# A change to a kernel

A Trainium2 kernel in raw Bass. Each change is traced through the code before it is run; then its result is given, and at the end why.

## The inputs

From the reference program:

~~~python
D_MODEL = 1024
BATCH = 1
SEQ = 256
DEPTH = 1
D_MIX = D_MODEL
ATT_HEADS = 8
ATT_HEAD_DIM = 64
ATT_WIDTH = ATT_HEADS * ATT_HEAD_DIM
DILATED_PATTERNS = ((128, 1), (512, 4), (2048, 16))
Q_BLOCK = 128
ROPE_THETA = 10000.0
GLA_HEADS = 4
GLA_KEY_DIM = 64
GLA_VAL_DIM = 128
GLA_KEY_WIDTH = GLA_HEADS * GLA_KEY_DIM
GLA_VAL_WIDTH = GLA_HEADS * GLA_VAL_DIM
GLA_GATE_RANK = 16
GLA_GATE_NORMALIZER = 16.0
GLA_CHUNK = 64
IN_SPLITS = (ATT_WIDTH, ATT_WIDTH, ATT_WIDTH, GLA_KEY_WIDTH, GLA_KEY_WIDTH,
             GLA_VAL_WIDTH, GLA_VAL_WIDTH, GLA_GATE_RANK)
D_IN = sum(IN_SPLITS)
N_EXPERTS = 32
TOP_K = 4
D_FF = D_MODEL
SWIGLU_LIMIT = 7.0
SWIGLU_ALPHA = 1.702
MOE_BLOCK = 128
NORM_EPS = 1e-6
N_MOD = 6
DN_HEADS = 4
DN_HEAD_DIM = 128
DN_WIDTH = DN_HEADS * DN_HEAD_DIM
DN_CONV = 4
DN_CHUNK = 64
MB_HEADS = 8
MB_HEAD_DIM = 64
MB_WIDTH = MB_HEADS * MB_HEAD_DIM
MB_BLOCK = 256
MB_TOPK = 3
MB_QCHUNK = 32
N_BRANCH = 2
DEPTH_3 = 2
CHUNK = 64
HGRN_BLOCK = 16
A_DK = 128
def setup_inputs(seed=0):
    out = dict(first_inputs(seed))
    for name, value in second_inputs(seed + 1).items():
        if name != "x":
            out[name + "_2"] = value
    for name, value in third_inputs(seed + 2).items():
        if name != "x":
            out[name + "_3"] = value
    return out
def setup_inputs(seed=0):
    import zlib
    import numpy as np
    out = dict(_drawn_inputs(seed))
    spreads = {}
    factors = {'b_gate': 2.745,
     'router_b': 2.98,
     'b_gate_up': 7.382,
     'b_down': 8.0,
     'g_post_ffn': 3.481,
     'g_pre_2': 5.869,
     'g_post_2': 8.0,
     'dn_norm_g_2': 8.0,
     'norm_mix_g_3': 6.987,
     'norm_ffn_g_3': 7.462,
     'hgrn_norm_g_3': 8.0,
     'odd_conv_b_3': 200.0,
     'odd_norm_g_3': 200.0,
     'ffn_conv_b_3': 8.0,
     'final_g_3': 21.263,
     'odd_conv_w_3': 3.844}
    for name, (base, spread) in spreads.items():
        noise = np.random.default_rng([zlib.crc32(name.encode()), seed]).standard_normal(out[name].shape)
        drawn = base * np.exp(spread * noise) if base else spread * noise
        out[name] = jnp.asarray(drawn.astype(out[name].dtype))
    for name, factor in factors.items():
        out[name] = (out[name] * factor).astype(out[name].dtype)
    return out
~~~

## The kernel

This version passes the check below. Parts that the changes do not touch are left out, as marked.

~~~python
from contextlib import ExitStack
import numpy as np
import concourse.bass as bass
from concourse import mybir
ALU = mybir.AluOpType
ACT = mybir.ActivationFunctionType
F32 = mybir.dt.float32
U32 = mybir.dt.uint32
I32 = mybir.dt.int32
AX = mybir.AxisListType
ADD, SUB, MUL, MAX, MIN = ALU.add, ALU.subtract, ALU.mult, ALU.max, ALU.min
D = 1024
EPS = 1e-6
NEG = -1e30
# ... lines 15 to 21 stand in the diff
    same = (p // 64) == (f // 64)
    c = {}
    c["ident"] = p == f
    c["ones"] = np.ones((128, 128))
    c["U64"] = (p <= f) & same
    c["SU64"] = (p < f) & same
    c["UF"] = p <= f
    c["LF"] = p >= f
    c["SU"] = p < f
    c["B64"] = same
    c["NM"] = np.where(p < f, 0.0, NEG)
    for L in (1, 2, 4, 8, 16, 32, 64):
        c[f"H{L}"] = (p // (2 * L) == f // (2 * L)) & (p % (2 * L) < L) & (f % (2 * L) >= L)
    k = np.arange(256)[None, :]
    for t in (0, 1):
        d = (t * 128 + p) - k
# ... lines 38 to 49 left out
    c["iota"] = np.broadcast_to(np.arange(128)[None, :], (128, 128))
    t = np.arange(256)[None, :]
    c["R64"] = np.broadcast_to((t % 64 != 0), (128, 256))
    c["R128"] = np.broadcast_to((t % 128 != 0), (128, 256))
    at, cols, n = {}, [], 0
    for name, v in c.items():
        v = np.ascontiguousarray(v, dtype=np.float32)
        at[name] = (n, n + v.shape[1])
        n += v.shape[1]
        cols.append(v)
    return at, np.concatenate(cols, axis=1)
# ... lines 61 to 69 left out
def flat(x, out):
    if x is None:
        return out
    if isinstance(x, tuple):
        out.append(x)
    else:
        for y in x:
            flat(y, out)
    return out
class Queue:
    def __init__(self, sem, chain):
        self.sem, self.n, self.ops, self.pend, self.chain = sem, 0, [], [], chain
    @property
    def last(self):
        return (self.sem, self.n)
    def do(self, fn, after=None, sig=True):
        waits = flat(after, list(self.pend))
        if self.chain and self.n:
            waits.append(self.last)
        self.pend = []
        if sig:
            self.n += 1
        self.ops.append((waits, fn, (self.sem, 1) if sig else None))
        return self.last if sig else None
    def dma(self, out, in_, sem, after=None):
        waits = flat(after, list(self.pend))
        self.pend = []
        self.ops.append((waits, lambda e: e.dma_start(out, in_), (sem, 16)))
    def raw(self, fn):
        self.ops.append((None, fn, None))
    def emit(self, eng):
        seen = {}
        outer = None
        for waits, fn, inc in self.ops:
            if waits is None:
                outer = fn(eng, seen, outer)
                continue
            for sem, val in waits:
                if seen.get(sem.name, 0) < val:
                    eng.wait_ge(sem, val)
                    seen[sem.name] = val
# ... lines 111 to 113 left out
    def tt(self, out, a, b, op, after=None):
        return self.do(lambda e: e.tensor_tensor(out, a, b, op), after)
    def ts(self, out, a, s1, op0, s2=None, op1=None, after=None):
        if op1 is None:
            return self.do(lambda e: e.tensor_scalar(out, a, s1, None, op0), after)
        return self.do(lambda e: e.tensor_scalar(out, a, s1, s2, op0, op1), after)
    def stt(self, out, a, s, b, op0, op1, after=None):
        return self.do(lambda e: e.scalar_tensor_tensor(out=out, in0=a, scalar=s, in1=b, op0=op0, op1=op1), after)
    def ttr(self, out, a, b, op0, op1, init, acc, after=None):
        return self.do(lambda e: e.tensor_tensor_reduce(out, a, b, 1.0, init, op0, op1, acc), after)
    def cp(self, out, a, after=None):
        return self.do(lambda e: e.tensor_copy(out, a), after)
    def red(self, out, a, op, after=None):
        return self.do(lambda e: e.tensor_reduce(out, a, AX.X, op), after)
    def rec(self, out, a, after=None):
        return self.do(lambda e: e.reciprocal(out, a), after)
    def scan(self, out, a, b, init, op0, op1, after=None):
        return self.do(lambda e: e.tensor_tensor_scan(out, a, b, init, op0, op1), after)
    def cpred(self, out, mask, data, after=None):
        return self.do(lambda e: e.copy_predicated(out, mask, data), after)
    def mset(self, out, v, after=None):
        return self.do(lambda e: e.memset(out, v), after)
    def act(self, out, a, func, bias=None, scale=None, acc=None, after=None):
        kw = {}
        if bias is not None:
            kw["bias"] = bias
        if scale is not None:
            kw["scale"] = scale
        if acc is not None:
            kw["accum_out"] = acc
        return self.do(lambda e: e.activation(out, a, func, **kw), after)
    def mm(self, out, lhsT, rhs, start, stop, after=None, sig=False):
        return self.do(lambda e: e.matmul(out, lhsT, rhs, start=start, stop=stop, skip_group_check=True), after, sig)
    def mms(self, out, pairs, after=None, sig=True, start=True, stop=True):
        n = len(pairs)
        tok = None
        for i, (a, b) in enumerate(pairs):
            tok = self.mm(out, a, b, start and i == 0, stop and i == n - 1, after if i == 0 else None,
                          sig and i == n - 1)
        return tok
    def tr(self, out, in_, ident, after=None, sig=False):
        return self.do(lambda e: e.transpose(out, in_, ident), after, sig)
class Banks:
    def __init__(self, ps):
        self.ps, self.k, self.free = ps, 0, [None] * 8
# ... lines 159 to 164 left out
        self.banks, self.i, self.ap, self.free = banks, i, ap, free
    def done(self, *toks):
        self.banks.free[self.i] = list(toks)
class Loads:
    def __init__(self, sem):
        self.sem, self.n = sem, 0
    def go(self, q, out, in_, after=None):
        q.dma(out, in_, self.sem, after)
        self.n += 16
    @property
    def tok(self):
        return (self.sem, self.n)
class Weights:
    def __init__(self, q, tiles, sems):
        self.q, self.tiles, self.sems = q, tiles, sems
        self.k, self.uses = 0, [0] * len(tiles)
        self.free = [None] * len(tiles)
    def load(self, src, kc, n):
# ... lines 183 to 186 left out
        self.q.dma(ap, src, self.sems[i], self.free[i])
        self.uses[i] += 1
        self.free[i] = None
        return Tile(self, i, ap, (self.sems[i], 16 * self.uses[i]))
class Tile:
    def __init__(self, ring, i, ap, tok):
        self.ring, self.i, self.ap, self.tok = ring, i, ap, tok
    def done(self, *toks):
        self.ring.free[self.i] = list(toks)
def build(nc, T, out, parts="123", flip=False):
    at, _ = const_table()
# ... lines 198 to 203 left out
    with ctx:
        def sem(name):
            return ctx.enter_context(nc.semaphore(name))
        nsb = [0]
        def sb(name, shape, dt=F32, c=None):
            nsb[0] += 1
            return (c or ctx).enter_context(nc.sbuf_tensor(f"{name}_{nsb[0]}", shape, dt))
        PE, AC, VE, PO, SP = (
            Queue(sem(f"s_{x}"), x in ("act", "dve", "pool")) for x in ("pe", "act", "dve", "pool", "sp"))
        ps = ctx.enter_context(nc.psum_tensor("ps", [128, 8, 512], F32))
        B = Banks(ps)
        NS = 4
        SLOT = 8 * 520
        ring = Weights(SP, [sb(f"w{i}", [128, SLOT]) for i in range(NS)], [sem(f"s_w{i}") for i in range(NS)])
# ... lines 218 to 223 left out
        MOD = sb("MOD", [128, 14, 8])
        GR = sb("GR", [128, 5, D])
        AC2 = sb("AC2", [128, 4, 512])
# ... lines 227 to 229 left out
        def C(name, a=0, b=None):
            lo, hi = at[name]
            return CT[:, lo + a:(hi if b is None else lo + b)]
        def V(name, j=0, k=1):
            return VT[:, vat[name] + j:vat[name] + j + k]
        ident = C("ident")
        ones = C("ones")
        def barrier():
            toks = [q.last for q in (PE, AC, VE, PO) if q.n]
            for q in (PE, AC, VE, PO):
                q.pend = q.pend + toks
        nsem = [0]
        def loads(name):
            nsem[0] += 1
            return Loads(sem(f"s_l{nsem[0]}_{name}"))
        with ExitStack() as ph:
            VR = sb("VR", [128, NV, 128], c=ph)
            lc = loads("const")
            lc.go(AC, CT[:, :], T["consts"])
            lc.go(AC, SEL[:, :], T["sel"])
            lx = loads("x")
            lx.go(AC, X[:, :, :], T["x"].rearrange("a (t p) d -> p (a t) d", p=128))
            lv = loads("vecs")
            VR0 = VE.mset(VR[:, NV - 1, :], 0.0)
            for name, r in VECS:
                a = T[name]
                names = " ".join(f"a{i}" for i in range(len(a.shape)))
                src = a.rearrange(f"{names} -> ({names})").rearrange("(r q) -> r q", q=128)
                done = 0
                while done < r:
                    g = vat[name] + done
                    k = min(r - done, 128 - g % 128)
                    lv.go(AC, VR[g % 128:g % 128 + k, g // 128, :], src[done:done + k, :],
# ... lines 263 to 266 left out
            for i in range(NV):
                b = b0 if i < 4 else b1
                PE.tr(b.ap[:, (i % 4) * 128:(i % 4) * 128 + 128], VR[:, i, :], ident,
                      [lc.tok, lv.tok, VR0], sig=True)
            t0 = VE.cp(VT[:, 0:512], b0.ap, PE.last)
            t1 = VE.cp(VT[:, 512:NV * 128], b1.ap[:, 0:NV * 128 - 512], PE.last)
# ... lines 273 to 275 left out
        barrier()
        accfree = [None, None]
        nacc = [0]
        def ada_acc(src, c0, ccol):
            i = nacc[0] % 2
            nacc[0] += 1
            w = ring.load(src[:, c0:c0 + 512].rearrange("(k p) n -> p k n", p=128), 8, 512)
            toks = [None, None]
            for k in range(8):
                acc = AC2[:, 2 * i + k % 2, :]
                if k < 2:
                    toks[k] = VE.ts(acc, w.ap[:, k, :], CS[:, ccol + k:ccol + k + 1], MUL,
                                    after=[w.tok, accfree[i]])
                else:
                    toks[k % 2] = VE.stt(acc, w.ap[:, k, :], CS[:, ccol + k:ccol + k + 1], acc, MUL, ADD,
                                         after=[toks[k % 2]])
            w.done(toks[1])
            return i, toks
        class AdaCols:
            def __init__(self, src, c0, ccol, bias, g, slot):
                self.a = (src, c0, ccol, bias, g, slot)
                self.j = 0
                self.tok = None
            def step(self):
                src, c0, ccol, bias, g, slot = self.a
                j = self.j
                if j == 0:
# ... lines 303 to 312 stand in the diff
                if j < 2:
                    t = VE.tt(o, b.ap[:, 0:4], bv, ADD, PE.last)
                    b.done(t)
                else:
                    t = VE.stt(o, b.ap[:, 0:4], 1.0, bv, ADD, ADD, PE.last)
                    b.done(t)
                    t = VE.tt(o, o, VT[:, g + 4 * (j - 2):g + 4 * (j - 2) + 4], MUL, t)
                self.toks.append(t)
                self.j += 1
                if self.j == 4:
                    self.tok = self.toks
                    return True
                return False
        rowfree = [None]
        gbfree = [None]
        class AdaRow:
            def __init__(self, src, c0, ccol, bias, gpost, slot, after=None):
                self.a = (src, c0, ccol, bias, gpost, slot)
                self.j = 0
                self.after = after
            def step(self):
                src, c0, ccol, bias, gpost, slot = self.a
                if self.j == 0:
                    self.l = loads("row")
                    self.l.go(PO, ROW[0:1, :], bias, rowfree[0])
                    if gpost is not None:
                        self.l.go(PO, GB[:, :], gpost.broadcast_to([128, D]), gbfree[0])
                    self.toks = []
# ... lines 341 to 348 stand in the diff
                o = GR[:, slot, 512 * j:512 * j + 512]
                if gpost is not None:
                    t = VE.tt(o, b.ap, GB[:, 512 * j:512 * j + 512], MUL, [t, self.l.tok, self.after])
                    gbfree[0] = t
                else:
                    t = VE.cp(o, b.ap, [t, self.after])
                b.done(t)
                self.toks.append(t)
                self.j += 1
                if self.j == 2:
                    self.tok = self.toks
                    return True
                return False
        def rstd(ins, n, width, scratch, dst, after):
            for i in range(n):
                t = AC.act(scratch, ins(i), ACT.Square, acc=st[:, 32 + i:33 + i], after=[after])
            t = AC.act(st[:, 40:40 + n], st[:, 32:32 + n], ACT.Sqrt, bias=EPSC[:, :], scale=1.0 / width, after=t)
            return VE.rec(dst, st[:, 40:40 + n], t)
        def to_features(src, dst, scale, shift, after, ncols=8):
            toks = []
            for k in range(0, ncols, 2):
                b = B.take()
                m = min(2, ncols - k)
                for j in range(m):
                    for t in range(2):
                        tp = PE.tr(b.ap[:, j * 256 + t * 128:j * 256 + t * 128 + 128], src(t, k + j), ident,
                                   [after, b.free], sig=(j == m - 1 and t == 1))
                fr = []
                for j in range(m):
                    o, i_ = dst[:, k + j, :], b.ap[:, j * 256:j * 256 + 256]
                    s_, b_ = scale(k + j), shift(k + j)
                    dve = (k // 2) % 2
                    if s_ is None:
                        fr.append(VE.cp(o, i_, tp) if dve else AC.act(o, i_, ACT.Copy, after=tp))
                    elif b_ is None:
                        fr.append(VE.ts(o, i_, s_, MUL, after=tp) if dve else
                                  AC.act(o, i_, ACT.Copy, scale=s_, after=tp))
                    elif dve:
                        fr.append(VE.ts(o, i_, s_, MUL, b_, ADD, tp))
                    else:
                        fr.append(AC.act(o, i_, ACT.Identity, bias=b_, scale=s_, after=tp))
                b.done(*fr)
                toks += fr
            return toks
        def norm_mod(XN, HT, slot, modtok, after):
            t = rstd(lambda i: X[:, i, :], 2, D, XN[:, 0, :], st[:, 0:2], after)
            a = VE.ts(XN[:, 0, :], X[:, 0, :], st[:, 0:1], MUL, after=t)
            b = VE.ts(XN[:, 1, :], X[:, 1, :], st[:, 1:2], MUL)
            return to_features(lambda t_, k: XN[:, t_, k * 128:(k + 1) * 128], HT,
                               lambda k: MOD[:, 2 * slot + 1, k:k + 1], lambda k: MOD[:, 2 * slot, k:k + 1],
                               [a, b, modtok])
        def wtile(src, c0, n, r0=0, rows=1024):
            return ring.load(src[r0:r0 + rows, c0:c0 + n].rearrange("(k p) n -> p k n", p=128), rows // 128, n)
        def feat(w, c, m, HT, b, col, after):
            kc = w.ap.shape[1]
            return PE.mms(b.ap[0:m, col:col + 256], [(w.ap[:, k, c:c + m], HT[:, k, :]) for k in range(kc)],
                          [w.tok, b.free, after])
        def toks_(w, c, n, HT, t, b, col, after, start=True, stop=True, k0=0):
            kc = w.ap.shape[1]
            return PE.mms(b.ap[:, col:col + n],
                          [(HT[:, k0 + k, t * 128:(t + 1) * 128], w.ap[:, k, c:c + n]) for k in range(kc)],
                          [w.tok, b.free, after], start=start, stop=stop)
        def feats(w, ntile, HT, after, put):
            for j in range(0, ntile, 2):
                b = B.take()
                fr = []
                for i in range(min(2, ntile - j)):
                    tp = feat(w, (j + i) * 128, 128, HT, b, i * 256, after)
                for i in range(min(2, ntile - j)):
                    fr.append(put(j + i, b.ap[:, i * 256:i * 256 + 256], tp))
                b.done(*fr)
            w.done(tp)
        def bytoks(w, c, n, HT, after, put, done=True):
# ... lines 422 to 446 left out
        def softmax_attn(ph, qT, kT, v, mask, O, after):
# ... lines 448 to 451 left out
            for t in range(2):
# ... lines 453 to 474 left out
                for h in range(0, 8, 2):
                    b = B.take()
                    for i in range(2):
                        et = AC.act(SB[:, h + i, c0:c0 + nk], SB[:, h + i, c0:c0 + nk], ACT.Exp,
                                    bias=mx[:, t, h + i:h + i + 1], acc=mx[:, 2 + t, h + i:h + i + 1], after=nt)
# ... lines 480 to 506 left out
        pending = []
        def background(n=1):
            for _ in range(n):
                if pending and pending[0].step():
                    pending.pop(0)
        def first():
# ... lines 513 to 517 left out
            with ExitStack() as ph:
                XN = sb("XN", [128, 2, D], c=ph)
# ... lines 520 to 525 left out
                def rope(w, dst, cn, sn):
                    toks = []
# ... lines 528 to 554 left out
                bb = sb("bb", [128, 2, 256], c=ph)
# ... lines 556 to 576 left out
                fr = [VE.ts(la[:, j, :], b.ap[:, j * 256:j * 256 + 256], V("b_gate", j), ADD, after=tp) for j in range(2)]
# ... lines 578 to 583 left out
                for j in range(2):
                    a2 = VE.scan(bb[:, j, :], C("R64"), la[:, j, :], 0.0, MUL, ADD, a)
# ... lines 586 to 592 left out
                x1 = AC.act(qdf, bbf, ACT.Exp, scale=1.0 / 16, after=a2)
                x2 = AC.act(kif, bbf, ACT.Exp, scale=-1.0 / 16, after=a2)
                x3 = VE.tt(ke[:, :, :].rearrange("p a (n c) -> p (a n) c", c=64),
# ... lines 596 to 598 left out
                x1 = VE.tt(qdf, qdf, qgf, MUL, [x1, AC.last])
                x2 = VE.tt(kif, kif, kgf, MUL, x2)
# ... lines 601 to 604 left out
                barrier()
# ... lines 606 to 614 left out
                AT = sb("AT", [128, 8, 128], c=ph)
# ... lines 616 to 630 left out
                S = sb("S", [128, 4, 2, 128], c=ph)
# ... lines 632 to 651 left out
                for t in range(2):
                    bs = [B.take(), B.take()]
                    for par in range(2):
                        for j in range(2):
                            hd = 2 * j + par
                            o = bs[par].ap[:, j * 128:j * 128 + 128]
                            PE.mm(o, AT[:, t * 4 + hd, :], vg[:, t, hd * 128:hd * 128 + 128], True, False,
# ... lines 659 to 665 left out
                    G = XN[:, t, 0:512]
                    for par in range(2):
                        a = VE.cp(G.rearrange("p (j a d) -> p j a d", j=2, a=2)[:, :, par, :],
                                  bs[par].ap[:, 0:256].rearrange("p (j d) -> p j d", j=2), tp)
                        bs[par].done(a)
                    g = Bank(B, 0, G, None)
# ... lines 672 to 676 left out
                gr = AdaRow(wm, 2048, 0, T["b_mod"][:, 2048:3072], T["g_post_mix"], 0)
                while not gr.step():
                    pass
                Y = XN
                out_proj([(T["w_out"][0], 0, 8)], OT, tf,
                         lambda t, half, p, tp: AC.act(Y[:, t, half * 512:half * 512 + 512], p, ACT.Copy, after=tp))
                post_norm(Y, 0, AC.last, O[:, 0, :], gr.tok)
            barrier()
# ... lines 685 to 688 left out
        def moe(m2):
            wgu, wd = T["w_gate_up"][0], T["w_down"][0]
            ph = ExitStack()
            with ph:
                XN = sb("XN2", [128, 2, D], c=ph)
# ... lines 694 to 698 left out
                lr.go(PO, RW[:, :, :], T["router_w"][0].rearrange("(k p) e -> p k e", p=128))
                lr.go(PO, RB[:, :], T["router_b"].broadcast_to([128, 32]))
                lr.go(PO, BD[:, :], T["b_down"][0])
                h = norm_mod(XN, HT, 1, m2.tok, None)
                lg = sb("lg", [128, 2, 32], c=ph)
                G = sb("G", [128, 2, 32], c=ph)
                rk = sb("rk", [128, 2, 32], c=ph)
# ... lines 706 to 709 left out
                one32 = C("ones", 0, 32)
                for t in range(2):
                    b = B.take()
                    tp = PE.mms(b.ap[:, 0:32], [(HT[:, k, t * 128:t * 128 + 128], RW[:, k, :]) for k in range(8)],
                                [h, lr.tok, b.free])
                    a = VE.tt(lg[:, t, :], b.ap[:, 0:32], RB[:, :], ADD, [tp, lr.tok, VE.last])
                    b.done(a)
                    a = VE.do(lambda e, t=t: e.max(m8[:, t, :], lg[:, t, :]), a)
                    gt, eq, cs, x = (w4[:, i, :] for i in range(4))
                    a1 = VE.ts(gt, lg[:, t, :], m8[:, t, 3:4], ALU.is_gt, after=a)
                    a2 = VE.ts(eq, lg[:, t, :], m8[:, t, 3:4], ALU.is_equal)
                    VE.red(c4[:, t, 0:1], gt, ADD, a1)
                    a3 = VE.scan(cs, one32, eq, 0.0, MUL, ADD, a2)
                    a3 = VE.ts(x, cs, c4[:, t, 0:1], ADD, 4.5, ALU.is_lt, a3)
                    a3 = VE.tt(x, x, eq, MUL, a3)
                    a3 = VE.tt(sl[:, t, :], x, gt, ADD, a3)
                    n1 = VE.ts(c4[:, t, 1:2], m8[:, t, 0:1], -1.0, MUL)
                    e1 = AC.act(x, lg[:, t, :], ACT.Exp, bias=c4[:, t, 1:2], after=[a3, n1])
                    a3 = VE.ttr(G[:, t, :], x, sl[:, t, :], MUL, ADD, 0.0, c4[:, t, 2:3], e1)
                    a3 = VE.rec(c4[:, t, 3:4], c4[:, t, 2:3], a3)
# ... lines 730 to 737 stand in the diff
                tp = PE.mms(b.ap[:, 64:96], [(ones, sl[:, 0, :]), (ones, sl[:, 1, :])])
                for t in range(2):
# ... lines 740 to 749 stand in the diff
                for t in range(2):
                    tp = PE.tr(b.ap[0:32, t * 128:t * 128 + 128], G[:, t, :], ident, [tG, b.free], sig=True)
                a = VE.cp(GT[:, :], b.ap[0:32, 0:256], tp)
                b.done(a)
                ta = None
                for t in range(2):
                    for hf in range(2):
                        b = B.take()
                        tp = PE.mm(b.ap, GT[:, t * 128:t * 128 + 128], BD[:, hf * 512:hf * 512 + 512], True, True,
                                   [a, b.free, lr.tok], sig=True)
# ... lines 760 to 791 stand in the diff
                        for j in range(4):
                            f = (k + j) * 128
# ... lines 794 to 908 stand in the diff
            return ap.unsqueeze(1).broadcast_to([128, n, ap.shape[1]])
        def ex(ap, n):
            return ap.unsqueeze(2).broadcast_to([128, ap.shape[1], n])
        def heads(ap, n):
            return ap.rearrange("p (h d) -> p h d", h=n)
        def second():
            wi = T["w_in_2"][0]
            with ExitStack() as ph:
                XN = sb("XN3", [128, 2, D], c=ph)
                HT = sb("HT3", [128, 8, 256], c=ph)
                O = sb("O3", [128, 2, D], c=ph)
                h = norm_mod(XN, HT, 2, mods[2].tok, None)
                zd = sb("zd", [128, 2, 512], c=ph)
                CO = sb("CO", [128, 12, 256], c=ph)
                BG = sb("BG", [128, 2, 8], c=ph)
                AD = sb("AD", [128, 8], c=ph)
                zm = sb("zm", [128, 2, 512], c=ph)
                ld = loads("decay")
                ld.go(PO, AD[:, 0:4], T["a_log_2"].broadcast_to([128, 4]))
                ld.go(PO, AD[:, 4:8], T["dt_bias_2"].broadcast_to([128, 4]))
# ... lines 929 to 936 left out
                for g in range(3):
                    i = g % 2
                    cw = []
                    def put(j, p, tp, i=i):
                        return AC.act(CI[:, i, j, 3:259], p, ACT.Copy, after=[tp, ct[i], z])
                    feats(wtile(wi, 512 * g, 512), 4, HT, h, put)
                    a = AC.last
                    for j in range(4):
                        f = 4 * g + j
                        VE.ts(CO[:, f, :], CI[:, i, j, 0:256], V("conv_w_2", f), MUL, after=a)
                        for k in range(1, 4):
                            ct[i] = VE.stt(CO[:, f, :], CI[:, i, j, k:k + 256], V("conv_w_2", 12 * k + f),
# ... lines 949 to 951 left out
                w = wtile(wi, 1536, 520)
# ... lines 953 to 958 left out
                a = VE.cp(bg, b.ap[:, 0:16].rearrange("p (t c) -> p t c", t=2), tp)
                b.done(a)
                sp = st[:, 0:8].rearrange("p (t c) -> p t c", t=2)
                a1 = AC.act(BG[:, :, 0:4], BG[:, :, 0:4], ACT.Sigmoid, after=a)
                a2 = VE.tt(BG[:, :, 4:8], BG[:, :, 4:8], AD[:, 4:8].unsqueeze(1).broadcast_to([128, 2, 4]), ADD, ld.tok)
                a2 = AC.act(sp, BG[:, :, 4:8], ACT.Abs, after=a2)
                a2 = AC.act(sp, sp, ACT.Exp, scale=-1.0)
                a2 = AC.act(sp, sp, ACT.Ln, bias=1.0)
                a3 = AC.act(AD[:, 0:4], AD[:, 0:4], ACT.Exp, after=ld.tok)
                a2 = VE.stt(BG[:, :, 4:8], BG[:, :, 4:8], 0.0, sp, MAX, ADD, [a2, a3])
                a2 = VE.stt(BG[:, :, 4:8], BG[:, :, 4:8], -1.0, AD[:, 0:4].unsqueeze(1).broadcast_to([128, 2, 4]), MUL, MUL)
                tbg = [a1, a2]
                feats(wtile(wi, 2056, 512), 4, HT, h, lambda j, p, tp: AC.act(qm[:, j, :], p, ACT.Copy, scale=0.125, after=tp))
                feats(wtile(wi, 2568, 512), 4, HT, h, lambda j, p, tp: AC.act(km[:, j, :], p, ACT.Copy, after=tp))
                bytoks(wtile(wi, 3080, 512), 0, 512, HT, h, lambda t, p, tp: AC.act(vm[:, t, :], p, ACT.Copy, after=tp))
                bytoks(wtile(wi, 3592, 512), 0, 512, HT, h, lambda t, p, tp: AC.act(zm[:, t, :], p, ACT.Silu, after=tp))
                cb.close()
                barrier()
                with ExitStack() as pa:
                    to = softmax_attn(pa, qm, km, vm, lambda t: C(f"CB{t}"), lambda t: O[:, t, 512:1024], [AC.last])
# ... lines 979 to 981 left out
                barrier()
# ... lines 983 to 997 left out
                GC = sb("GC", [128, 2, 4, 4], c=pd)
# ... lines 999 to 1003 left out
                for t in range(2):
                    a = VE.cp(GC[:, t, 0, :], b.ap[:, 8 * t:8 * t + 4], tp)
                    a2 = VE.tt(GC[:, t, 2, :], b.ap[:, 8 * t + 4:8 * t + 8], GC[:, t, 0, :], SUB, a)
# ... lines 1007 to 1062 left out
                for L in (2, 4, 8, 16, 32):
                    for t in range(2):
# ... lines 1065 to 1071 left out
                        ty = AC.act(p["Y"][:, :], b.ap, ACT.Copy, after=tp)
# ... lines 1073 to 1132 left out
                barrier()
# ... lines 1134 to 1153 left out
                Y = XN
# ... lines 1155 to 1157 left out
            barrier()
# ... lines 1159 to 1165 left out
        def ffn(layer, slot, grslot, modtok, growtok):
            w_in, w_out = T["ffn_w_in_3"][layer], T["ffn_w_out_3"][layer]
            with ExitStack() as ph:
                XN = sb(f"XF{layer}", [128, 2, D], c=ph)
# ... lines 1170 to 1174 left out
                hold = [None, None]
# ... lines 1176 to 1192 left out
                ta = AC.last
# ... lines 1194 to 1199 left out
            barrier()
        def even(modtok, growtok):
            wi = T["even_w_in_3"][0]
            with ExitStack() as ph:
                XN = sb("XE3", [128, 2, D], c=ph)
# ... lines 1205 to 1317 left out
            barrier()
        def odd(modtok, growtok):
            wi = T["odd_w_in_3"][0]
            with ExitStack() as ph:
                XN = sb("XO3", [128, 2, D], c=ph)
# ... lines 1323 to 1344 left out
                ig, lf, bs_, cm, nm, one = (E8[:, i, :] for i in range(6))
# ... lines 1346 to 1433 left out
            barrier()
        def third():
# ... lines 1436 to 1447 left out
            barrier()
        a2, b2_, a3, b3 = T["w_ada_2"][0], T["b_ada_2"], T["ada_w_3"], T["ada_b_3"]
        v2, v3 = vat["b_ada_2"], vat["ada_b_3"]
        mods = {2: AdaCols(a2, 0, 8, v2, vat["g_pre_2"], 2)}
        rows = {1: AdaRow(T["w_mod"][0], 5120, 0, T["b_mod"][:, 5120:6144], T["g_post_ffn"], 1),
                2: AdaRow(a2, 2048, 8, b2_[:, 2048:3072], T["g_post_2"], 2)}
        for l in range(2):
            nm, nf = vat["norm_mix_g_3"] + 8 * l, vat["norm_ffn_g_3"] + 8 * l
# ... lines 1456 to 1481 left out
        AC.raw(lambda e, seen, outer: e.wait_ge(lo.sem, lo.n))
        with nc.Block() as block:
            @block.tensor
            def _(eng):
                PE.emit(eng)
            @block.scalar
            def _(eng):
                AC.emit(eng)
            @block.vector
            def _(eng):
                VE.emit(eng)
            @block.gpsimd
            def _(eng):
                PO.emit(eng)
            @block.sync
            def _(eng):
                SP.emit(eng)
def make(nc, shapes, parts="123", flip=False):
    T = {}
    for name, shape in shapes.items():
        T[name] = nc.dram_tensor(f"in_{name}", shape, F32, kind="ExternalInput").ap()
# ... lines 1503 to 1516 left out
~~~

## The check

Each version is built for the chip and then run in the instruction-level simulator with its race detector on. The run must end, and the outputs must be finite and agree with the reference within bounds. A version can fail by a data race, a semaphore race, a deadlock, NaN or inf, wrong values, a read of memory that it has not written, or a refusal by the build. The simulator fills memory that was never written with NaN and refuses most reads of bytes that still belong to an earlier tile. The race detector takes semaphore waits and drains, with what follows from them, as order. Queue order serves between TensorE's matmuls and transposes, except in the row-tile case below; on another engine it does not order a compute instruction's write after an earlier compute instruction's read, whatever the distance. It also counts as data races, when nothing orders them, two engines on one PSUM bank and 32-partition quadrant, reads included; two matmuls from different row tiles of one tiling mode into one bank and quadrant; and two Pool instructions in which different Q7 cores both read or both write the same 16 partitions, the cores being counted from each operand's start partition. A wait on an engine's compute instruction covers its earlier compute instructions. Most reads of SBUF or PSUM bytes last written under another tensor's name are refused, padding included.

## Change 1, to the kernel above

~~~diff
--- before.py
+++ after.py
@@ -15,7 +15,6 @@
 E_N = 32
 FFN = 2816
 FT = FFN // 128
-CAP = 128
 def const_table():
     p = np.arange(128)[:, None]
     f = np.arange(128)[None, :]
@@ -303,10 +302,10 @@
                     self.toks = []
                 i, toks = ada_acc(src, c0 + 512 * j, ccol)
                 b = B.take()
+                toks = VE.tt(AC2[:, 2 * i, :], AC2[:, 2 * i, :], AC2[:, 2 * i + 1, :], ADD, toks)
                 for f in range(4):
-                    for h in range(2):
-                        PE.mm(b.ap[:, f:f + 1], AC2[:, 2 * i + h, f * 128:(f + 1) * 128], ones[:, 0:1],
-                              h == 0, h == 1, [toks, b.free], sig=True)
+                    PE.mm(b.ap[:, f:f + 1], AC2[:, 2 * i, f * 128:(f + 1) * 128], ones[:, 0:1], True, True,
+                          [toks, b.free], sig=True)
                 accfree[i] = PE.last
                 o = MOD[:, 2 * slot + j // 2, 4 * (j % 2):4 * (j % 2) + 4]
                 bv = VT[:, bias + 4 * j:bias + 4 * j + 4]
@@ -341,8 +340,8 @@
                 j = self.j
                 i, toks = ada_acc(src, c0 + 512 * j, ccol)
                 b = B.take()
+                toks = VE.tt(AC2[:, 2 * i, :], AC2[:, 2 * i, :], AC2[:, 2 * i + 1, :], ADD, toks)
                 PE.mm(b.ap, ones, AC2[:, 2 * i, :], True, False, [toks, b.free])
-                PE.mm(b.ap, ones, AC2[:, 2 * i + 1, :], False, False)
                 t = PE.mm(b.ap, ones[0:1, :], ROW[0:1, 512 * j:512 * j + 512], False, True, self.l.tok, sig=True)
                 accfree[i] = t
                 rowfree[0] = t
@@ -730,8 +729,8 @@
                     a3 = VE.ts(G[:, t, :], G[:, t, :], c4[:, t, 3:4], MUL, after=a3)
                 tG = a3
                 cnt = sb("cnt", [128, 32], c=ph)
-                flag = sb("flag", [128, 2], I32, c=ph)
-                mxc = sb("mxc", [128, 2], c=ph)
+                flag = sb("flag", [128, 33], I32, c=ph)
+                mxc = sb("mxc", [128, 33], c=ph)
                 b = B.take()
                 PE.mm(b.ap[:, 0:32], C("SU"), sl[:, 0, :], True, True, [tG, b.free])
                 PE.mms(b.ap[:, 32:64], [(ones, sl[:, 0, :]), (C("SU"), sl[:, 1, :])])
@@ -740,10 +739,11 @@
                     a = VE.stt(rk[:, t, :], b.ap[:, 32 * t:32 * t + 32], 1.0, sl[:, t, :], ADD, MUL, tp)
                     a = VE.ts(rk[:, t, :], rk[:, t, :], -1.0, ADD, after=a)
                 trk = a
-                a = VE.red(mxc[:, 0:1], b.ap[:, 64:96], MAX)
+                a = VE.red(mxc[:, 32:33], b.ap[:, 64:96], MAX)
+                a = VE.ts(mxc[:, 0:32], b.ap[:, 64:96], -1.0 if flip else 64.5, ALU.is_gt)
                 b.done(a)
-                a = VE.ts(mxc[:, 1:2], mxc[:, 0:1], -1.0 if flip else float(CAP) + 0.5, ALU.is_gt, after=a)
-                tflag = VE.cp(flag[:, 0:1], mxc[:, 1:2], a)
+                a = VE.ts(mxc[:, 32:33], mxc[:, 32:33], -1.0 if flip else 192.5, ALU.is_gt)
+                tflag = VE.cp(flag[:, :], mxc[:, :])
                 ACCM = sb("ACCM", [128, 2, D], c=ph)
                 GT = sb("GT", [32, 256], c=ph)
                 b = B.take()
@@ -760,32 +760,40 @@
                         ta = VE.cp(ACCM[:, t, hf * 512:hf * 512 + 512], b.ap, tp)
                         b.done(ta)
                 PG = sb("PG", [128, 2, 2, 128], c=ph)
-                PGT = sb("PGT", [128, 256], c=ph)
-                XE = sb("XE", [128, 8, 128], c=ph)
-                BR = sb("BR", [1, 2, 2048], c=ph)
+                PGT = sb("PGT", [128, 2, 256], c=ph)
+                XE = sb("XE", [128, 2, 8, 128], c=ph)
+                BR = sb("BR", [33, 2048], c=ph)
                 BB = sb("BB", [128, 2048], c=ph)
                 T1 = sb("T1", [128, 512], c=ph)
                 T2 = sb("T2", [128, 256], c=ph)
+                AT = sb("AT2", [128, 8, 128], c=ph)
                 A_ = HT[:, 0:4, :].rearrange("p k t -> p (k t)")
                 Y = HT[:, 4:8, :].rearrange("p k t -> p (k t)")
-                AT = sb("AT2", [128, 8, 128], c=ph)
                 iota = C("iota")
-                hold = {"br": [None, None], "bb": None, "xe": None, "pg": None, "pgt": None, "at": None, "y": None,
-                        "acc": [ta]}
-                lbr = [Loads(sem("s_br0")), Loads(sem("s_br1"))]
-                def expert(e, blk):
-                    i = e % 2
-                    lbr[i].go(AC, BR[0:1, i, :], T["b_gate_up"][0:1, e, :], hold["br"][i])
-                    bt = PO.do(lambda g, i=i: g.partition_broadcast(BB[:, :], BR[0:1, i, :], 128),
-                               [lbr[i].tok, hold["bb"]])
-                    hold["br"][i] = bt
-                    for t in range(2):
-                        s1 = rk[:, t, e:e + 1]
-                        src = iota
-                        VE.ts(PG[:, 0, t, :], src, float(blk * CAP), ADD, s1, ALU.is_equal, [trk, hold["pg"]])
-                    pg = VE.last
-                    for t in range(2):
-                        pg2 = VE.ts(PG[:, 1, t, :], PG[:, 0, t, :], G[:, t, e:e + 1], MUL, after=pg)
+                hold = {"br": None, "bb": None, "xe": [None, None], "pg": None, "pgt": [None, None], "at": None,
+                        "y": None, "sc": None, "acc": ta}
+                lbr = Loads(sem("s_br"))
+                def gather(es, i, base):
+                    for j, e in enumerate(es):
+                        lbr.go(AC, BR[32 * j:32 * j + 1, :], T["b_gate_up"][0:1, e, :], hold["br"])
+                    PO.pend = flat(hold["bb"], list(PO.pend))
+                    for j in reversed(range(len(es))):
+                        m = 128 if j == len(es) - 1 else 64
+                        bt = PO.do(lambda g, j=j, m=m: g.partition_broadcast(BB[0:m, :], BR[32 * j:32 * j + 1, :], m),
+                                   lbr.tok)
+                    hold["br"] = bt
+                    if base is None:
+                        shape = [128, 2, 2, 64]
+                        v = [PG[:, x, :, :].rearrange("p t (e s) -> p t e s", e=2) for x in range(2)]
+                        io = iota[:, 0:64].unsqueeze(1).unsqueeze(1).broadcast_to(shape)
+                        VE.tt(v[0], io, rk[:, :, es[0]:es[0] + 2].unsqueeze(3).broadcast_to(shape), ALU.is_equal,
+                              [trk, hold["pg"]])
+                        pg = VE.tt(v[1], v[0], G[:, :, es[0]:es[0] + 2].unsqueeze(3).broadcast_to(shape), MUL)
+                    else:
+                        for t in range(2):
+                            VE.ts(PG[:, 0, t, :], iota, float(base), ADD, rk[:, t, es[0]:es[0] + 1], ALU.is_equal,
+                                  [trk, hold["pg"]])
+                            pg = VE.ts(PG[:, 1, t, :], PG[:, 0, t, :], G[:, t, es[0]:es[0] + 1], MUL)
                     xt = []
                     for k in range(0, 8, 4):
                         b = B.take()
@@ -794,115 +802,142 @@
                             tp = PE.mms(b.ap[:, j * 128:j * 128 + 128],
                                         [(XN[:, t, f:f + 128], PG[:, 0, t, :]) for t in range(2)], [pg, b.free],
                                         sig=j == 3)
-                        fr = []
                         for j in range(4):
-                            fr.append(AC.act(XE[:, k + j, :], b.ap[:, j * 128:j * 128 + 128], ACT.Identity,
-                                             bias=MOD[:, 2, k + j:k + j + 1], scale=MOD[:, 3, k + j:k + j + 1],
-                                             after=[tp, hold["xe"]]))
-                        b.done(fr[-1])
-                        xt += fr
+                            xt = AC.act(XE[:, i, k + j, :], b.ap[:, j * 128:j * 128 + 128], ACT.Identity,
+                                        bias=MOD[:, 2, k + j:k + j + 1], scale=MOD[:, 3, k + j:k + j + 1],
+                                        after=[tp, hold["xe"][i]])
+                        b.done(xt)
                     b = B.take()
                     for t in range(2):
-                        tp = PE.tr(b.ap[:, t * 128:t * 128 + 128], PG[:, 1, t, :], ident, [pg2, b.free], sig=True)
+                        tp = PE.tr(b.ap[:, t * 128:t * 128 + 128], PG[:, 1, t, :], ident, [pg, b.free], sig=t == 1)
                     hold["pg"] = tp
-                    tpg = AC.act(PGT[:, :], b.ap[:, 0:256], ACT.Copy, after=[tp, hold["pgt"]])
+                    tpg = AC.act(PGT[:, i, :], b.ap[:, 0:256], ACT.Copy, after=[tp, hold["pgt"][i]])
                     b.done(tpg)
-                    at_ = []
+                    return es, i, bt, xt, tpg
+                def stream(es, src, c, lhs, b, after):
+                    ws = [wtile(src[e], c * 512, 512) for e in es]
+                    m = 128 // len(es)
+                    for k in range(8):
+                        for j, w in enumerate(ws):
+                            tp = PE.mm(b.ap[j * m:j * m + m, :], lhs[:, k, j * m:j * m + m], w.ap[:, k, :], k == 0, k == 7,
+                                       [w.tok, b.free, after], sig=k == 7)
+                    for w in ws:
+                        w.done(tp)
+                    return tp
+                def gate_up(x):
+                    es, i, bt, xt, _ = x
                     for q in range(4):
-                        w = wtile(wgu[e], q * 512, 512)
                         b = B.take()
-                        tp = PE.mms(b.ap, [(XE[:, k, :], w.ap[:, k, :]) for k in range(8)], [w.tok, b.free, xt])
-                        w.done(tp)
-                        x = VE.tt(T1[:, :], b.ap, BB[:, q * 512:q * 512 + 512], ADD, [tp, bt, VE.last])
-                        b.done(x)
+                        tp = stream(es, wgu, q, XE[:, i], b, xt)
+                        a = VE.tt(T1[:, :], b.ap, BB[:, q * 512:q * 512 + 512], ADD, [tp, bt])
+                        b.done(a)
                         v = T1[:, :].rearrange("p (n a) -> p n a", a=2)
-                        x1 = VE.ts(v[:, :, 0], v[:, :, 0], 7.0, MIN, after=[x])
-                        x2 = AC.act(T2[:, :], v[:, :, 0], ACT.Sigmoid, scale=1.702, after=[x1, VE.last])
-                        x3 = VE.ts(v[:, :, 1], v[:, :, 1], 7.0, MIN, -7.0, MAX)
-                        x3 = VE.stt(v[:, :, 1], v[:, :, 1], 1.0, v[:, :, 0], ADD, MUL, x3)
-                        x3 = VE.tt(A_[:, q * 256:q * 256 + 256], v[:, :, 1], T2[:, :], MUL, [x2, x3, hold["at"]])
-                        at_.append(x3)
-                    hold["bb"] = x3
-                    hold["xe"] = tp
+                        a = VE.ts(v[:, :, 0], v[:, :, 0], 7.0, MIN)
+                        a2 = AC.act(T2[:, :], v[:, :, 0], ACT.Sigmoid, scale=1.702, after=a)
+                        VE.ts(v[:, :, 1], v[:, :, 1], 7.0, MIN, -7.0, MAX)
+                        VE.stt(v[:, :, 1], v[:, :, 1], 1.0, v[:, :, 0], ADD, MUL)
+                        a = VE.tt(A_[:, q * 256:q * 256 + 256], v[:, :, 1], T2[:, :], MUL, [a2, hold["at"]])
+                    hold["bb"] = a
+                    hold["xe"][i] = tp
+                    return a
+                def down(x, ta_):
+                    es = x[0]
                     for k in range(0, 8, 4):
                         b = B.take()
                         for j in range(4):
                             tp = PE.tr(b.ap[:, j * 128:j * 128 + 128], A_[:, (k + j) * 128:(k + j) * 128 + 128], ident,
-                                       [at_, b.free], sig=j == 3)
-                        x = AC.act(AT[:, k:k + 4, :].rearrange("p k n -> p (k n)"), b.ap, ACT.Copy,
-                                   after=[tp, hold["y"]])
-                        b.done(x)
+                                       [ta_, b.free], sig=j == 3)
+                        a = AC.act(AT[:, k:k + 4, :].rearrange("p k n -> p (k n)"), b.ap, ACT.Copy, after=[tp, hold["y"]])
+                        b.done(a)
                     hold["at"] = tp
                     for hf in range(2):
-                        w = wtile(wd[e], hf * 512, 512)
                         b = B.take()
-                        tp = PE.mms(b.ap, [(AT[:, k, :], w.ap[:, k, :]) for k in range(8)], [w.tok, b.free, x])
-                        w.done(tp)
-                        yt = AC.act(Y[:, hf * 512:hf * 512 + 512], b.ap, ACT.Copy, after=[tp, hold["pgt"]])
-                        b.done(yt)
+                        tp = stream(es, wd, hf, AT, b, a)
+                        ty = AC.act(Y[:, hf * 512:hf * 512 + 512], b.ap, ACT.Copy, after=[tp, hold["sc"]])
+                        b.done(ty)
                     hold["y"] = tp
-                    na = []
+                    return ty
+                def scatter(x, ty):
+                    i, tpg = x[1], x[4]
                     for t in range(2):
                         for hf in range(2):
                             b = B.take()
-                            tp = PE.mm(b.ap, PGT[:, t * 128:t * 128 + 128], Y[:, hf * 512:hf * 512 + 512], True, True,
-                                       [yt, tpg, b.free], sig=True)
-                            a = VE.tt(ACCM[:, t, hf * 512:hf * 512 + 512], ACCM[:, t, hf * 512:hf * 512 + 512], b.ap,
-                                      ADD, [tp, hold["acc"]])
-                            b.done(a)
-                            na.append(a)
-                    hold["pgt"] = tp
-                    hold["acc"] = na
+                            tp = PE.mm(b.ap, PGT[:, i, t * 128:t * 128 + 128], Y[:, hf * 512:hf * 512 + 512], True, True,
+                                       [ty, tpg, b.free], sig=True)
+                            hold["acc"] = VE.tt(ACCM[:, t, hf * 512:hf * 512 + 512], ACCM[:, t, hf * 512:hf * 512 + 512],
+                                                b.ap, ADD, tp)
+                            b.done(hold["acc"])
+                    hold["sc"] = tp
+                    hold["pgt"][i] = tp
+                x = gather((0, 1), 0, None)
+                for pr in range(E_N // 2):
+                    a = gate_up(x)
+                    nx = gather((2 * pr + 2, 2 * pr + 3), (pr + 1) % 2, None) if pr < E_N // 2 - 1 else None
+                    y = down(x, a)
+                    scatter(x, y)
+                    x = nx
+                    if pending and (pending[0] is rows.get(1) or pending[0] is mods.get(2)):
+                        background(1)
+                queues = (PE, AC, VE, PO, SP)
+                def branch(bit, body):
+                    barrier()
+                    ends = [q.last for q in queues[:4]]
+                    start = [q.n for q in queues]
+                    uses = list(ring.uses)
+                    nbr = lbr.n
+                    for q in queues:
+                        def enter(e, seen, outer):
+                            kept = dict(seen)
+                            for s_, v_ in [tflag] + ends:
+                                if kept.get(s_.name, 0) < v_:
+                                    e.wait_ge(s_, v_)
+                                    kept[s_.name] = v_
+                            seen.clear()
+                            seen.update(kept)
+                            reg = e.value_load(flag[0:1, bit:bit + 1], min_val=0, max_val=1)
+                            g = e.If(reg == 1)
+                            g.__enter__()
+                            return (g, kept)
+                        q.raw(enter)
+                        q.pend = []
+                    B.free = [None] * 8
+                    body()
+                    toks = [q.last for q in queues[:4]]
+                    more = {q.sem.name: [(q.sem, q.n - s_)] for q, s_ in zip(queues, start)}
+                    more[SP.sem.name] = [(s_, 16 * (u1 - u0)) for s_, u1, u0 in zip(ring.sems, ring.uses, uses)]
+                    more[AC.sem.name] += [(lbr.sem, lbr.n - nbr)]
+                    dma_ends = [(s_, 16 * u) for s_, u in zip(ring.sems, uses)] + [(lbr.sem, nbr)]
+                    for q in queues:
+                        def leave(e, seen, outer, q=q):
+                            for s_, v_ in toks:
+                                if seen.get(s_.name, 0) < v_:
+                                    e.wait_ge(s_, v_)
+                            g, kept = outer
+                            g.__exit__(None, None, None)
+                            with e.Else():
+                                if q is SP or q is AC:
+                                    for s_, v_ in dma_ends:
+                                        if v_:
+                                            e.wait_ge(s_, v_)
+                                for s_, n_ in more[q.sem.name]:
+                                    if n_:
+                                        e.sem_inc(s_, n_)
+                            seen.clear()
+                            seen.update(kept)
+                            return None
+                        q.raw(leave)
+                    ring.free = [toks[0]] * NS
+                    B.free = [None] * 8
+                def alone(e, base):
+                    x = gather((e,), 0, base)
+                    scatter(x, down(x, gate_up(x)))
                 for e in range(E_N):
-                    expert(e, 1 if flip else 0)
-                    background(1)
-                barrier()
-                queues = (PE, AC, VE, PO, SP)
-                toks = [q.last for q in (PE, AC, VE, PO)]
-                keep = [(q.sem, q.n) for q in queues]
-                ring_keep = (list(ring.uses), [x for x in ring.sems], ring.k)
-                for q, nm in zip(queues, ("pe", "act", "dve", "pool", "sp")):
-                    q.raw(lambda e, seen, outer, q=q: enter(e, seen))
-                def enter(e, seen):
-                    kept = dict(seen)
-                    for s_, v_ in [tflag] + toks:
-                        if seen.get(s_.name, 0) < v_:
-                            e.wait_ge(s_, v_)
-                            kept[s_.name] = v_
-                    seen.update(kept)
-                    reg = e.value_load(flag[0:1, 0:1], min_val=0, max_val=1)
-                    g = e.If(reg == 1)
-                    g.__enter__()
-                    return (g, kept)
-                for q, nm in zip(queues, ("pe", "act", "dve", "pool", "sp")):
-                    q.sem, q.n = sem(f"s_{nm}_more"), 0
-                    q.pend = []
-                ring.sems = [sem(f"s_wm{i}") for i in range(NS)]
-                ring.uses = [0] * NS
-                ring.free = [toks[0]] * NS
-                oldlbr = lbr[:]
-                lbr[0], lbr[1] = Loads(sem("s_brm0")), Loads(sem("s_brm1"))
-                B.free = [None] * 8
-                hold.update({"br": [None, None], "bb": None, "xe": None, "pg": None, "pgt": None, "at": None, "y": None,
-                             "acc": None})
-                for e in range(E_N):
-                    expert(e, 0 if flip else 1)
-                ends = [q.last for q in (PE, AC, VE, PO)]
-                def leave(e, seen, outer):
-                    for s_, v_ in ends:
-                        if seen.get(s_.name, 0) < v_:
-                            e.wait_ge(s_, v_)
-                    g, kept = outer
-                    g.__exit__(None, None, None)
-                    seen.clear()
-                    seen.update(kept)
-                    return None
-                for q, k in zip(queues, keep):
-                    q.raw(leave)
-                    q.sem, q.n = k
-                ring.uses, ring.sems, ring.k = ring_keep
-                ring.free = [toks[0]] * NS
-                B.free = [None] * 8
+                    branch(e, lambda: alone(e, 64))
+                def rest():
+                    for e in range(E_N):
+                        alone(e, 192)
+                branch(E_N, rest)
+                toks = [VE.last]
                 post_norm(ACCM, 1, toks, XN[:, 0, :], rows[1].tok)
             barrier()
         def bc(ap, n):
~~~

### Trace

1. Hunks in order.
 - `CAP` is removed.
 - AdaCols and AdaRow add the two AC2 halves on VectorE, so one matmul replaces a pair.
 - `flag` and `mxc` grow to 33 columns: one threshold per expert at 64.5, and the maximum at 192.5.
 - PGT and XE get a second index, BR becomes [33,2048], and one semaphore `s_br` replaces four.
 - `expert` is split into `gather`, `stream`, `gate_up`, `down` and `scatter`. Experts run in pairs, 64 slots each, pipelined one pair ahead.
 - The single conditional becomes 33 calls of `branch`, which balance semaphores in an Else.
 - Background steps are limited to `rows[1]` and `mods[2]`.

2. Ada halves. `toks = VE.tt(AC2[:, 2 * i, :], ...)` waits on both accumulator tokens, and PE waits on that sum. `accfree[i]` is the later PE token, and the next `VE.ts` on half i waits for it. The odd half is read only by VE, whose queue is chained (`"act", "dve", "pool"`), so each instruction waits for the one before. The four one-column matmuls each start and stop. Clearing bits of the bank does no harm there, since none of them accumulates. In AdaRow the K=128 start and the K=1 add stay in one group, and their adjacency is as it was minus one matmul.

3. Flags. `mxc[:, 32:33]` comes from the reduce and `mxc[:, 0:32]` from the PSUM counts. Column 32 is then thresholded and all 33 columns are copied, so every flag column is written. The chain orders these. `b.done(a)` names the later PSUM read, which covers the reduce. The `cnt` tile is not read in the printed lines.

4. Coverage of ranks. Pairs compare ranks with iota 0..63. `alone(e, 64)` takes 64..191 if the count is at least 65. `rest` takes 192..319 if any count is at least 193. A count is at most 256, so every rank is met once. An unselected token has rank -1 and matches nothing. Could both paths take the same rank? 63 and 64 split cleanly, as do 191 and 192.

5. Operands of the pair comparison. PG viewed as [128,2,2,64], iota with two zero steps, and rk with steps 32, 1, 0 give three free dimensions each, which the three-pattern layout of `tensor_tensor` has. All partitions start at 0. PG columns 0..63 belong to the even expert and 64..127 to the odd.

6. Bias rows. Two DMAs raise `s_br` to 32, and both broadcasts wait on 32, the full total. The Trainium skill's DMA page warns that where two DMAs in flight share a semaphore a lower count can be filled early; the full total is what is waited for. The next pair's loads wait on `hold["br"]`, so no later increment can fill the count. Do the two Pool broadcasts collide on BB[0:64]? The j=1 broadcast writes 0..127 first, then j=0 overwrites 0..63. Pool is chained, so a completion wait separates them. The source at partition 32 is written by its own DMA; partitions 1..31 of BR are never read. Whether the broadcast accepts a source at partition 32 the Trainium skill does not say.

7. BB reuse. Trip 0: `hold["bb"]` is None. Trip 1's gather is issued after `gate_up` of pair 0, whose last VE token becomes the wait of the first broadcast through `PO.pend`. The chain covers the second broadcast.

8. `stream`. With two experts, j=0 writes bank partitions 0..63 and j=1 writes 64..127, with K=128 for both. These are different column tiles over one row range. Does the second `first_mm` clear the first group's bits? The Trainium skill's PSUM page gives the zero region as the bank times the written quadrants: 0-1 against 2-3, so it does not. `tp` is the j=1 token at k=7, later in PE order, and serves both tiles. Two of four ring slots are taken per step, and each slot's free token lies earlier in program order. That leaves no cycle.

9. `gate_up` waits. The removed `VE.last` entries are replaced by the chain. T1 is rewritten after the previous trip's last VE product, which waited for the sigmoid reading T1. The sigmoid writing T2 waits on a VE token later than the product that read T2. A_ waits on `hold["at"]`, the transposes of the previous `down`. For trip 0, A_ overlays HT, read by the router matmuls; VE had waited for those.

10. Double buffers. Pair 1 uses XE slot 1 and pair 2 slot 0: `hold["xe"][0]` is pair 0's last gate matmul. PGT slot 0 waits on pair 0's scatter, already issued. PG is single: `hold["pg"]` is the last transpose, which covers the gather matmuls on PE. Y waits on `hold["sc"]` and AT on `hold["y"]`. Pair 15 has `nx` None, so the loop ends cleanly.

11. `branch`, taken. Each engine waits for `tflag` and `ends`, then loads its flag bit. Clearing `q.pend` loses nothing, because `enter` emits those waits itself. At exit every engine waits for the four compute ends; PE has by then waited for each weight DMA and Pool for the bias DMA.

12. `branch`, not taken. Each engine adds its own body count to its own semaphore. SP adds 16 times the ring uses and AC adds 16 for `s_br`, after waiting for all earlier DMA counts. Could such an increment satisfy an earlier wait? Both incrementers first wait until the old value is reached, so a concurrent wait for that value is already met by the proper increments. `seen` is reset to `kept`, so later waits are emitted again. For bit 32 the same arithmetic covers 32 experts. SP's own zero count is replaced by the ring list.

13. After the branches, `VE.last` reaches AC on either path. XN as scratch is overwritten by AC, which waited for PE's reads at `enter` and, if taken, at `leave`.

14. Background. Sixteen chances serve six steps of `rows[1]` and `mods[2]`. The old loop gave 32. Where the other entries are then drained lies in left-out lines, as does the order of `pending`. The printed lines do not show a failure.

15. Space: XE adds 4096 bytes, PGT 1024 and flags 248, while BR gives back 8192. The total falls. The 33 register loads per engine are another build question, on which the Trainium skill does not say.

16. No fault follows from the printed lines. The riskiest new access is the semaphore balancing in the Else, closed by the `dma_ends` waits and the `ends` waits in `enter`. Left open are the broadcast source at partition 32, the drain of `pending` and the builder's limits on registers. The forecast is a pass.

Verdict before the run: it passes the check (chance of passing: 70 in 100).

### Result

The version passed the check.

## Why change 1 passed

A near version failed with a data race:

~~~text
RaceCondition: Single-core race (core 0)
WRITE(O_35) without proper synchronization with prior op WRITE(BR_62) that updates s_br to 16, but this WRITE only waited on s_br >= 0. The prior op is SDMA packets on HWDGE queue of SP (qSPDynamicHW) engines 0 (#19 on engine 0).
Prior Instruction I-27438 :  SP DMACopy out=[dt.float32@BR_62_set:[[2048, 1], [1, 2048]]] in=[dt.float32@in_b_gate_up_set:[[2048, 1], [1, 2048]]] queue=qSPDynamicHW mode=Copy oob_is_err=True cce_op=AluOpType.bypass single_packet=False ant_dge_precooked=True  update:S[s_br]+=16
[cut]
~~~

From that version to this one:

~~~diff
--- before.py
+++ after.py
@@ -776,5 +776,5 @@
                 def gather(es, i, base):
                     for j, e in enumerate(es):
-                        lbr.go(SP, BR[32 * j:32 * j + 1, :], T["b_gate_up"][0:1, e, :], hold["br"])
+                        lbr.go(AC, BR[32 * j:32 * j + 1, :], T["b_gate_up"][0:1, e, :], hold["br"])
                     PO.pend = flat(hold["bb"], list(PO.pend))
                     for j in reversed(range(len(es))):
@@ -906,5 +906,5 @@
                     more = {q.sem.name: [(q.sem, q.n - s_)] for q, s_ in zip(queues, start)}
                     more[SP.sem.name] = [(s_, 16 * (u1 - u0)) for s_, u1, u0 in zip(ring.sems, ring.uses, uses)]
-                    more[SP.sem.name] += [(lbr.sem, lbr.n - nbr)]
+                    more[AC.sem.name] += [(lbr.sem, lbr.n - nbr)]
                     dma_ends = [(s_, 16 * u) for s_, u in zip(ring.sems, uses)] + [(lbr.sem, nbr)]
                     for q in queues:
@@ -916,5 +916,5 @@
                             g.__exit__(None, None, None)
                             with e.Else():
-                                if q is SP:
+                                if q is SP or q is AC:
                                     for s_, v_ in dma_ends:
                                         if v_:
~~~

The easiest place to break is the first bias load. In the first `gather`, `hold["br"]` is None, so `lbr.go(...)` carries no wait of its own, and BR lies in space that an earlier phase gave back.

What orders it is the issuing queue. `barrier()` adds its tokens only to `for q in (PE, AC, VE, PO)`; SP gets none. With `lbr.go(AC, ...)` the load stands behind the ACT instructions of `norm_mod`, and the first ACT-queue operation after the barrier, at the latest the first of those, carries the barrier tokens. The sequencer therefore passes those waits before it dispatches the DMA.

The near version issued the load from SP, whose weight loads wait only for their ring slots in persistent tiles. SP could therefore issue it while an earlier phase was still running. The message shows this: the SP DMACopy into `BR_62` came before a `WRITE(O_35)` that had waited only on `s_br >= 0`. By the name counter `O_35` was allocated before `BR_62`; it is likely the O of `first`, whose allocation is not printed.

The deciding rule comes from the code's `barrier()`. The Trainium skill's DMA page adds that semaphore waits happen on the issuing sequencer before dispatch. The passing kernel before the change loaded BR from AC too. The other two differing places, `more[AC.sem.name]` and `if q is SP or q is AC`, only move the Else accounting with the load.

On a chip. No chip run of this version is shown, and a pass in the simulator leaves that open.

The trace in hindsight. The forecast was right.

Step 6 came nearest: "The next pair's loads wait on `hold["br"]`" is true, but the first pair's None was not tested against space left by an earlier phase, nor was the issuing queue. Step 16 therefore rests on the Else accounting and leaves the real risk unclosed.

Step 6 (broadcast source at partition 32) and step 15 (33 register loads) left doubts, which the result settles for the build and simulator only. Step 14 rested on left-out lines about `pending`; the pass settles that nothing failed there.

To carry over. When a DMA into a phase-local buffer is added or moved between queues, check that its queue receives the phase barrier's waits, above all for the first load, whose reuse token is still None.
